# A change to a kernel

A Trainium2 kernel in raw Bass. Each change is traced through the code before it is run; then its result is given, and at the end why.

## The inputs

From the reference program:

~~~python
D_MODEL = 1024
BATCH = 1
SEQ = 256
DEPTH = 2
N_META = 16
HEAD_DIM = 64
N_Q_HEADS = 8
N_KV_HEADS = 2
GROUP = N_Q_HEADS // N_KV_HEADS
ATTN_WIDTH = N_Q_HEADS * HEAD_DIM
KV_WIDTH = N_KV_HEADS * HEAD_DIM
WINDOW = 128
BLOCK = 128
CONV_CH = D_MODEL // 2
CONV_WIDTH = 31
N_BUCKETS = 32
MAX_DISTANCE = 128
D_FF = 2816
N_EXPERTS = 8
TOP_K = 2
D_EXPERT = 1408
N_DENSE = (DEPTH + 1) // 2
N_MOE = DEPTH // 2
ALPHA = (2 * DEPTH) ** 0.25
BETA = (8 * DEPTH) ** -0.25
LN_EPS = 1e-5
Q_END = ATTN_WIDTH
K_END = Q_END + KV_WIDTH
V_END = K_END + KV_WIDTH
GLU_END = V_END + 2 * CONV_CH
GA_END = GLU_END + D_MODEL
GC_END = GA_END + D_MODEL
IN_WIDTH = GC_END
GRID_W = 64
CTX_LEN = 256
N_MIXERS = 2
N_HEADS = 16
HEAD_DIM_2 = D_MODEL // N_HEADS
NA_KH = 8
NA_KW = 16
NA_QCB = NA_KW
NA_KCB = 2 * NA_KW
WA_KV_HEADS = 4
WA_GROUPS = N_HEADS // WA_KV_HEADS
WA_WINDOW = 128
WA_BLOCK = 128
FFN_RES = 0.5
ROPE_BASE = 10000.0
N_MOD = 9
ALPHA_2 = (2 * DEPTH) ** 0.25
NEG_INF = -1e30
def setup_inputs(seed=0):
    out = dict(first_inputs(seed))
    for name, value in second_inputs(seed + 1).items():
        if name != "x":
            out[name + "_2"] = value
    return out
def setup_inputs(seed=0):
    import zlib
    import numpy as np
    out = dict(_drawn_inputs(seed))
    spreads = {}
    factors = {'conv_b': 4.659,
     'conv_ln_g': 14.112,
     'conv_ln_b': 26.286,
     'sinks': 23.664,
     'ctx_2': 121.39,
     'b_mod_2': 7.934,
     'na_rpb_2': 64.0,
     'wa_sinks_2': 143.894,
     'rel_bias': 2.817,
     'c_ctx_2': 3.21}
    for name, (base, spread) in spreads.items():
        noise = np.random.default_rng([zlib.crc32(name.encode()), seed]).standard_normal(out[name].shape)
        drawn = base * np.exp(spread * noise) if base else spread * noise
        out[name] = __import__('jax').numpy.asarray(drawn.astype(out[name].dtype))
    for name, factor in factors.items():
        out[name] = (out[name] * factor).astype(out[name].dtype)
    return out
~~~

## The kernel

This version passes the check below. Parts that the changes do not touch are left out, as marked.

~~~python
import math
from contextlib import ExitStack, nullcontext
import numpy as np
import concourse.bass as bass
import concourse.mybir as mybir
F32 = mybir.dt.float32
F32R = mybir.dt.float32r
U32 = mybir.dt.uint32
ACT = mybir.ActivationFunctionType
ALU = mybir.AluOpType
AX_X = mybir.AxisListType.X
P = 128
D = 1024
KC = D // P
NMETA, SEQ, CTX = 16, 256, 256
L1 = NMETA + SEQ
T2 = SEQ + CTX
# ... lines 18 to 21 left out
HD = 64
SCALE = HD ** -0.5
D_EXP = 1408
KH = D_EXP // P
# ... lines 26 to 29 left out
TAPS = 31
# ... lines 31 to 36 stand in the diff
RAW_SLOTS = 4
# ... lines 38 to 41 left out
U_ROW, U_AT = 320, 48
# ... lines 43 to 49 left out
MOD_STEPS = 2 * 9 * D // 256
MOD_EXPERTS = 6
MOD_PER_EXPERT = MOD_STEPS // MOD_EXPERTS
BW = 400
RPB_R, RPB_C = 15, 31
RPB_LEN = 16 * RPB_R * RPB_C
C_ID, C_PERM, C_COS, C_SIN = 0, 128, 256, 512
C_NAM, C_WAM, C_IOTA, C_END = 768, 832, 1344, 1352
# ... lines 58 to 64 left out
V_BM = V_DW + 2 * KCV * TAPS
# ... lines 66 to 101 left out
    def __init__(self, name, prev, kinds, cols, steps=None):
        self.name, self.prev, self.next, self.kinds, self.cols, self.steps = name, prev, None, kinds, cols, steps
        self.n = len(kinds)
        self.first = self.a0 = self.d0 = 0
        if prev is not None:
            prev.next = self
            self.first, self.a0, self.d0 = prev.first + prev.n, prev.evacs("a"), prev.evacs("d")
        self.p0, self.pieces = self.piece(0, 0), PIECES * self.n
# ... lines 110 to 121 left out
    def evacs(self, kind, s=None):
        d = self.kinds[:s].count("d")
        return self.d0 + d if kind == "d" else self.a0 + len(self.kinds[:s]) - d
# ... lines 125 to 157 left out
    ph = {}
    prev = None
    def add(name, kinds, cols=None, steps=None):
# ... lines 161 to 174 left out
    add_steps("naqkv", "a", linear_steps(eight * 2 + list(range(8, 12)), [LAT] * 8 + [CTXT] * 8 + [BOTH] * 4))
# ... lines 176 to 178 left out
    add_steps("waqkv", "a", linear_steps(list(range(6)) + [4, 5], [LAT] * 6 + [CTXT] * 2))
# ... lines 180 to 184 left out
    def __init__(self, ph, name, half, source, host, first, var, rstd, make):
        self.name, self.half, self.source, self.host, self.first = name, half, ph[source], ph[host], first
        self.q = self.ORDER.index((name, half))
        self.c0 = (LAT, CTXT)[half][0]
        self.t = slice(half * SEQ, half * SEQ + SEQ)
        self.mean, self.centre, self.var, self.rstd, self.make = 0, {0: (0, KC)}, var, rstd, make
        self.squares = {0: (0, 4), 1: (4, KC)}
        self.layer, self.idx = {"b1": (0, 0), "2a0": (0, 3), "2n0": (0, 6), "2b0": (1, 0), "2a1": (1, 3)}[name]
        self.table = ["2a0", "2n0", "2b0", "2a1", "b1"].index(name)
        self.gcol = {"2a0": V_B, "2n0": V_B + 16, "2b0": V_B + 32, "2a1": V_B + 48, "b1": V_LN2 + 16}[name]
    def base(self, c=0):
# ... lines 196 to 208 left out
    last = {n: ph[n].n - KH - KC for n in ("fa0", "fb0", "fa1")}
# ... lines 210 to 215 left out
    def __init__(self, sem):
        self.sem, self.n, self.off = sem, 0, 0
    def inc(self, ins, by=1):
        self.n += by
        ins.then_inc(self.sem, by)
        return ins
    @property
    def value(self):
        return self.n + self.off
def build(nc, ins, out):
    ph = plan()
# ... lines 227 to 232 left out
    ctx = ExitStack()
    with ctx:
        def sb(name, shape, dt=F32, where=None):
            return (where or ctx).enter_context(nc.sbuf_tensor(name, shape, dt))
        def sem(name):
            return ctx.enter_context(nc.semaphore(name))
# ... lines 239 to 245 left out
        UH2, UL2 = [t[:, U_AT:U_AT + KC * T2].rearrange("p (k t) -> p k t", k=KC) for t in (UHF, ULF)]
        TMP = sb("TMP", [P, 4, T2])
# ... lines 248 to 250 left out
        CST = sb("CST", [P, C_END])
        VEC = sb("VEC", [P, V_END])
        MOD = sb("MOD", [P, 2, MOD_STEPS, 2])
# ... lines 254 to 260 left out
        SK2 = sb("SK2", [P, 16])
        NSK1 = sb("NSK1", [P, 2, 8])
        NSK2 = sb("NSK2", [P, 16])
        NM = sb("NM", [P, 8])
        NMX = sb("NMX", [P, 8])
        DEN = sb("DEN", [P, 8])
        ESK = sb("ESK", [P, 8])
        RDEN = sb("RDEN", [P, 8])
# ... lines 269 to 275 left out
        FREE = sb("FREE", [P, 16])
        AB = sb("AB", [P, 5, 2, 2, KC])
# ... lines 278 to 285 left out
        MTILE = [MRAW[:, :], TMP[:, :, :].rearrange("p a b -> p (a b)")]
        SIL, HT = SILHT[:, 0:2, :], SILHT[:, 2:4, :]
# ... lines 288 to 298 stand in the diff
            CONV = sb("CONV", [P, KCV, L1], where=region)
            KZ = sb("KZ", [P, 2, L1], where=region)
# ... lines 301 to 307 left out
            with ExitStack() as sub:
                Q1 = sb("Q1", [P, 5, L1], where=sub)
                B1 = [sb(f"B1_{q}", [P, 8, n], where=sub) for q, n in enumerate((NMETA, NMETA + P, L1))]
# ... lines 311 to 317 stand in the diff
        mod_rows = nc.dram_tensor("mod_rows", (4, 2, MOD_STEPS, 256), F32, kind="Internal").ap()
        na_bias = nc.dram_tensor("na_bias", (8, 2, 64, 2, 2, SEQ), F32, kind="Internal").ap()
        IDENT = CST[:, C_ID:C_ID + P]
# ... lines 321 to 327 left out
        s_pc = sem("s_pc")
# ... lines 329 to 334 left out
        s_eva = sem("s_eva")
        s_evd = sem("s_evd")
        s_ms = sem("s_ms")
        s_uh = sem("s_uh")
        s_ul = sem("s_ul")
# ... lines 340 to 351 left out
        s_dve = sem("s_dve")
        s_sc = sem("s_sc")
        s_sb = sem("s_sb")
        s_ex = sem("s_ex")
        s_tp = sem("s_tp")
        s_pt = sem("s_pt")
        s_pv = sem("s_pv")
        s_o = sem("s_o")
        s_rd = sem("s_rd")
        s_ot = sem("s_ot")
# ... lines 362 to 368 stand in the diff
        s_nb = sem("s_nb")
# ... lines 370 to 388 left out
        s_rope = sem("s_rope")
# ... lines 390 to 403 left out
        U_BEFORE = ["win0", "ffn", "win1", "moe", "fa0", "fa0.1", "naqkv", "naqkv.1", "fb0", "fb0.1", "fa1", "fa1.1",
                    "waqkv", "waqkv.1", "fb1"]
        U_IDX = {n: k for k, n in enumerate(U_BEFORE)}
# ... lines 407 to 413 left out
        LN_BASE, base = {}, 0
# ... lines 415 to 420 left out
        SIL_BASE, base = {}, 0
# ... lines 422 to 424 left out
        HID_BASE, base = {}, 0
# ... lines 426 to 430 left out
        atts = {}
        unit = kvn = its = 0
        for name, nq, groups, inner, values in (
                ("b0", 3, 1, 4, 1), ("b1", 2, 1, 4, 1), ("na", 4, 1, 8, 8), ("wa", 2, 2, 4, 2)):
            a = atts[name] = Att()
# ... lines 436 to 442 stand in the diff
                a.layer = int(name[1])
                a.qts = [(0, NMETA), (NMETA, P), (NMETA + P, P)][-nq:]
                a.keys = [(0, NMETA), (0, NMETA + P), (0, L1)][-nq:]
                a.vt = [(0, NMETA), (NMETA, P), (NMETA + P, P)]
            else:
                a.layer = 0 if name == "na" else 1
# ... lines 449 to 464 stand in the diff
            a.hi = a.qts[-1][0] + a.qts[-1][1]
# ... lines 466 to 469 left out
        def slot_piece(p, t):
            x = PIECES * GATES_FROM + t + PIECE_SLOTS - 1
# ... lines 472 to 482 stand in the diff
            own = ([1, 0] if r == 0 else [2]) if len(a.qts) == 3 else [r]
            units = []
            for x, qt in enumerate(own):
                k0, nk = a.keys[qt]
                at = (0, 0) if x == 0 else (SEQ, 3 * P)
# ... lines 488 to 505 stand in the diff
            t = layer * 72 + idx * KC + c
# ... lines 507 to 537 left out
        def _(sp):
# ... lines 539 to 576 left out
            for i in range(DEPTH):
# ... lines 578 to 583 left out
                else:
                    for s, (_, _, k, _) in enumerate(ph["wo0"].steps[:RAW_SLOTS]):
                        load(ph["wo0"], s, ins["w_o"][0][k])
# ... lines 587 to 598 stand in the diff
                            load(ph["wo0"], s, ins["w_o"][0][k])
# ... lines 600 to 602 left out
            sp.wait_ge(s_ln, LN_BASE["2b1"] + KC)
# ... lines 604 to 606 left out
        def _(pool):
# ... lines 608 to 610 left out
            pool.memset(FREE[:, 0:1], 0.0).then_inc(s_mpc, 2)
            pool.memset(FREE[:, 1:2], 0.0).then_inc(s_mev, 2)
# ... lines 613 to 619 stand in the diff
                for qr in range(4):
                    for h in range(16):
                        src = bass.AP(tensor=rpb_rows.tensor,
                                      offset=h * RPB_R * RPB_C + (7 - qr) * RPB_C + 15,
                                      ap=[[RPB_LEN - 1, 64], [RPB_C, 4], [1, 64]])
                        dst = na_bias[h // 2, qr % 2, :, qr // 2, h % 2, :].rearrange("q (r k) -> q r k", r=4)
                        pool.dma_start(dst, src).then_inc(s_nas, 16)
            def bias_row_copies(layer):
                if layer == 0:
                    pool.wait_ge(s_brow, 4)
# ... lines 630 to 640 stand in the diff
                pool.memset(HPAD[:, :, 0:TAPS - 1], 0.0).then_inc(s_ms, 1)
                pool.wait_ge(s_ms, 4 + i)
                for half in range(2):
                    other = 1 - half
                    pool.memset(KZ[other * HD:other * HD + HD, half, :], 0.0).then_inc(s_zero, 1)
# ... lines 646 to 718 left out
            for c in range(KC):
                if c >= 4:
                    pool.wait_ge(s_ul, KC * U_IDX["fa0"] + c - 3)
                pool.tensor_scalar(TMP[:, c % 4, 0:CTX], H[:, c, L1:TALL], mod(0, 1, c, 1), mod(0, 0, c, 1),
                                   ALU.mult, ALU.add).then_inc(s_um, 1)
            for c in range(KC):
                x = H[:, c, L1:TALL]
                pool.tensor_scalar(x, x, ALPHA, None, ALU.mult).then_inc(s_hnew, 1)
            pool.wait_ge(s_ul, KC * (U_IDX["fa0"] + 1))
# ... lines 728 to 763 stand in the diff
            def piece_product(p, s, h, groups, arrives=None):
# ... lines 765 to 769 left out
                for g, x in order:
                    ps, terms, opens, closes = groups[g]
                    if arrives and g == 0:
                        pe.wait_ge(arrives[0], arrives[1][x])
                    col, mh, ml = terms[x]
# ... lines 775 to 849 left out
            def half_sum(hn, j):
# ... lines 851 to 853 left out
                if j == hn.var:
                    pe.wait_ge(s_s2p, (KC - 1) * (hn.q + 1))
                    pe.matmul(PS[7][:, 0:SEQ], ONES[:, :], TMP[:, 1, hn.t], start=True, stop=True).then_inc(s_hv, 1)
            def turned_pairs(r0, r1):
# ... lines 858 to 865 stand in the diff
                seen = []
                for s, (t, e, k, (c0, n)) in enumerate(p.steps):
# ... lines 868 to 917 left out
            def first_attention(i):
                a, p = atts[f"b{i}"], ph[f"win{i}"]
                def values():
                    pe.wait_ge(s_eva, p.evacs("a", GATES_FROM))
                    pe.wait_ge(s_evd, p.evacs("d", GATES_FROM))
                    pe.wait_ge(s_zero, 4 * (i + 1))
                    for j, (c, nt) in enumerate(a.vt):
                        last = pe.transpose(PS[6][0:nt, j * P:(j + 1) * P], Q1[:, 4, c:c + nt], IDENT)
                    last.then_inc(s_vt, 1)
                def scores(t):
                    if t >= 2:
                        pe.wait_ge(s_ex, a.unit0 + t - 1)
                    for _, it, half, qt, nk, _, at, _ in slot_units(a, t):
                        q0, nq = a.qts[qt]
                        last = pe.matmul(PS[4 + t % 2][0:nq, at:at + nk], Q1[:, it, q0:q0 + nq], KZ[:, half, 0:nk],
                                         start=True, stop=True)
                    last.then_inc(s_sc, 1)
# ... lines 935 to 947 left out
                def times_values(t):
# ... lines 949 to 953 left out
                    for y, (_, _, half, qt, _, tiles, _, to) in enumerate(units):
                        q0, nq = a.qts[qt]
                        for x, j in enumerate(tiles):
                            nt = a.vt[j][1]
# ... lines 958 to 962 left out
                def slot(t):
# ... lines 964 to 969 left out
                    if 0 <= t - 3 < SLOTS:
                        times_values(t - 3)
# ... lines 972 to 1040 stand in the diff
            pe.matmul(PS[6][0:8, 0:BW], RB[:, :], OHT[:, 0:BW], start=True, stop=True).then_inc(s_brow, 1)
# ... lines 1042 to 1073 left out
            in_steps("naqkv")
# ... lines 1075 to 1080 left out
            in_steps("waqkv")
# ... lines 1082 to 1090 left out
        def _(act):
# ... lines 1092 to 1243 left out
            def first_attention(i):
                a = atts[f"b{i}"]
                def values():
                    act.wait_ge(s_vt, a.kv0 + 1)
                    for half in range(2):
                        d = slice(half * HD, half * HD + HD)
                        act.activation(VZ[0:NMETA, half, d], PS[6][0:NMETA, d], ACT.Copy)
                        last = act.activation(VZ[:, half, P:3 * P].rearrange("p (j d) -> p j d", d=P)[:, :, d],
                                              PS[6][:, P:3 * P].rearrange("p (j d) -> p j d", d=P)[:, :, d], ACT.Copy)
                    last.then_inc(s_vs, 1)
                def exps(t):
                    act.wait_ge(s_sb, a.unit0 + t + 1)
                    for b, it, half, qt, nk, _, at, _ in slot_units(a, t):
                        nq = a.qts[qt][1]
                        act.activation(SB1[0:nq, t % 4, at:at + nk], PS[4 + t % 2][0:nq, at:at + nk], ACT.Exp,
                                       bias=NM[0:nq, b:b + 1], accum_out=DEN[0:nq, b:b + 1])
                        last = act.activation(ESK[0:nq, b:b + 1], SK1[0:nq, a.layer, 2 * it + half:2 * it + half + 1], ACT.Exp,
                                              bias=NM[0:nq, b:b + 1])
                    last.then_inc(s_ex, 1)
# ... lines 1263 to 1269 left out
                def copy_turned(t):
                    act.wait_ge(s_tp, a.unit0 + t + 1)
                    for _, _, _, qt, _, tiles, _, to in slot_units(a, t):
                        nq = a.qts[qt][1]
                        last = act.activation(PT1[0:NMETA, t % 2, to:to + nq], PS[6][0:NMETA, to:to + nq], ACT.Copy)
                        if len(tiles) > 1:
                            last = act.activation(PT1[:, t % 2, P:len(tiles) * P], PS[6][:, P:len(tiles) * P], ACT.Copy)
                    last.then_inc(s_pt, 1)
                def slot(t):
# ... lines 1279 to 1286 left out
                    if t >= 6 and t % 4 == 2:
                        it = (t - 6) // 4
                        act.wait_ge(s_pv, a.unit0 + 4 * (it + 1))
                        act.activation(AO[:, it, a.lo:a.hi], PS[7][:, a.lo:a.hi], ACT.Copy).then_inc(s_ao, 1)
# ... lines 1291 to 1354 stand in the diff
            act.wait_ge(s_vec, 16)
            norm("emb", H, H, V_EMB, 0, L1, u=plain_u("win0", 0, L1, "emb"))
            act.wait_ge(s_brow, 2)
            act.activation(BROW[:, 0:BW], PS[6][0:8, 0:BW], ACT.Copy).then_inc(s_brow, 1)
# ... lines 1359 to 1388 left out
                def rounded_out(it0, it1):
                    for it in range(it0, it1):
                        act.wait_ge(s_ao, 4 * i + it + 1)
                        act.activation(UH1[:, it, c0:c0 + n], AO[:, it, c0:c0 + n], ACT.Copy).then_inc(s_ath, 1)
# ... lines 1393 to 1433 left out
            in_steps("naqkv", qkv_copies("naqkv"))
# ... lines 1435 to 1438 left out
            in_steps("waqkv", qkv_copies("waqkv"))
# ... lines 1440 to 1447 left out
        def _(dve):
            own = Tally(s_dve)
# ... lines 1450 to 1466 stand in the diff
                dve.wait_ge(s_hi, p.piece(s, h) + 1)
                dve.tensor_tensor(WL[slot][:, 0:hi - lo], RAW[:, p.raw(s), lo:hi],
                                  WH[slot][:, 0:hi - lo].bitcast(F32), ALU.subtract).then_inc(s_lo, 1)
            def ahead(p, s, pieces=range(PIECES)):
                later = p.step_ahead(s)
# ... lines 1472 to 1643 left out
            def first_attention(i):
# ... lines 1645 to 1654 left out
                def biased(t):
                    dve.wait_ge(s_sc, a.unit0 + t + 1)
                    units = slot_units(a, t)
                    for _, it, half, qt, nk, _, at, _ in units:
                        nq = a.qts[qt][1]
                        ps = PS[4 + t % 2][0:nq, at:at + nk]
# ... lines 1661 to 1670 left out
                    last.then_inc(s_sb, 1)
                return normalised, biased
            def rotated(r0, r1):
# ... lines 1674 to 1743 stand in the diff
# ... lines 1744 to 1880 left out
    both = np.stack([g, u], 2).reshape(e, KC, P, 2, KH, P)
# ... lines 1882 to 1956 left out
~~~

## The check

Each version is built for the chip and then run in the instruction-level simulator with its race detector on. The run must end, and the outputs must be finite and agree with the reference within bounds. A version can fail by a data race, a semaphore race, a deadlock, NaN or inf, wrong values, a read of memory that it has not written, or a refusal by the build. The simulator fills memory that was never written with NaN and refuses most reads of bytes that still belong to an earlier tile. The race detector takes semaphore waits and drains, with what follows from them, as order. Queue order serves between TensorE's matmuls and transposes, except in the row-tile case below; on another engine it does not order a compute instruction's write after an earlier compute instruction's read, whatever the distance. It also counts as data races, when nothing orders them, two engines on one PSUM bank and 32-partition quadrant, reads included; two matmuls from different row tiles of one tiling mode into one bank and quadrant; and two Pool instructions in which different Q7 cores both read or both write the same 16 partitions, the cores being counted from each operand's start partition. A wait on an engine's compute instruction covers its earlier compute instructions. Most reads of SBUF or PSUM bytes last written under another tensor's name are refused, padding included.

## Change 1, to the kernel above

~~~diff
--- before.py
+++ after.py
@@ -31,6 +31,7 @@
 GATES_FROM = 7
 ROPE = [8, 9, 0, 1, 2, 3, 4, 5, 6, 7]
 ROPE_STEPS = {5: (0, 2), 6: (2, 4), 7: (4, 6)}
+ROPE_EARLY = 6
 SLOTS = 16
 NBUCK = 32
 NEG = -1e30
@@ -288,11 +289,9 @@
         CBB = [t[:, :].rearrange("p (t e c) -> p t e c", t=2, e=2) for t in (STD, RSTD)]
         with ExitStack() as region:
             QKV = sb("QKV", [P, 24, T2], where=region)
-            NB = sb("NB", [P, 2, 2, SEQ], where=region)
-            QS2 = sb("QS2", [P, 2, T2], where=region)
             SB2 = sb("SB2", [P, 4, T2], where=region)
-            PT2 = sb("PT2", [P, 2, T2], where=region)
-            OS2 = sb("OS2", [P, 4, P], where=region)
+            PT2 = sb("PT2", [P, 4, T2], where=region)
+            OS2 = sb("OS2", [P, 2, 4, P], where=region)
         with ExitStack() as region:
             SG = sb("SG", [P, 16, L1], where=region)
             HPAD = sb("HPAD", [P, KCV, TAPS - 1 + L1], where=region)
@@ -311,7 +310,8 @@
             with ExitStack() as sub:
                 MIXH = sb("MIXH", [P, KC, U_ROW], F32R, sub)
                 MIXL = sb("MIXL", [P, KC, U_ROW], F32R, sub)
-        PS = [ctx.enter_context(nc.psum_tensor(f"PS{b}", [P, 512], F32)) for b in range(8)]
+        PSA = ctx.enter_context(nc.psum_tensor("PS", [P, 8, 512], F32))
+        PS = [PSA[:, b, :] for b in range(8)]
         bias_row = nc.dram_tensor("bias_row", (8, 1, 2 * BW), F32, kind="Internal").ap()
         bias_rows = nc.dram_tensor("bias_rows", (8, P, 2 * BW), F32, kind="Internal").ap()
         rpb_rows = nc.dram_tensor("rpb_rows", (64, RPB_LEN), F32, kind="Internal").ap()
@@ -362,7 +362,6 @@
         s_ath = sem("s_ath")
         s_atl = sem("s_atl")
         s_zero = sem("s_zero")
-        s_stq = sem("s_stq")
         s_vt = sem("s_vt")
         s_vs = sem("s_vs")
         s_nbd = [sem(f"s_nbd{h}") for h in range(2)]
@@ -436,7 +435,7 @@
             a.name, a.groups, a.inner, a.values = name, groups, inner, values
             a.units = 2 * nq
             a.unit0, a.it0, a.kv0 = unit, its, kvn
-            unit += SLOTS if name[0] == "b" else a.units * groups * inner
+            unit += SLOTS if name[0] == "b" else nq * groups * inner
             its += groups * inner
             kvn += values
             if name[0] == "b":
@@ -449,16 +448,11 @@
                 a.qts = [(0, P), (P, P), (2 * P, P), (3 * P, P)][:nq]
                 a.keys = [(0, T2), (0, T2), (SEQ, CTX), (SEQ, CTX)][:nq]
                 a.vt = [(j * P, P) for j in range(4)]
-                a.qs, a.sbf, a.pt, a.os = QS2, SB2, PT2, OS2
                 first_v = 16 if name == "na" else 10
-                a.vsrc = a.vdst = [QKV[:, first_v + v, :] for v in range(values)]
-                if name == "na":
-                    a.keysof = lambda it, grp, c0, n: QKV[:, bass.ds(8 + it, 1), c0:c0 + n].rearrange("p a t -> p (a t)")
-                    a.valuesof = lambda it, grp, nt, col: QKV[0:nt, bass.ds(16 + it, 1), col:col + HD]\
-                        .rearrange("p a t -> p (a t)")
-                else:
-                    a.keysof = lambda it, grp, c0, n: QKV[:, 8 + grp, c0:c0 + n]
-                    a.valuesof = lambda it, grp, nt, col: QKV[0:nt, 10 + grp, col:col + HD]
+                a.vsrc = [QKV[:, first_v + v, :] for v in range(values)]
+                a.chunk = (lambda it: it) if name == "na" else (lambda it: it // 4)
+                a.key0, a.value0 = 8, first_v
+                a.total = nq * groups * inner
                 a.uh, a.ul = UH2, UL2
             a.sink = name != "na"
             a.lo = a.qts[0][0]
@@ -472,11 +466,9 @@
             return (p, *divmod(x, PIECES)) if x < p.pieces else (p.next, *divmod(x - p.pieces, PIECES))
         def multiplied(eng, p, s):
             eng.wait_ge(s_pc, p.piece(s, PIECES - 1) + 1)
-        def unit_of(a, u):
-            half, qt = divmod(u, len(a.qts))
+        def seen_by(a, qt):
             k0, nk = a.keys[qt]
-            tiles = [j for j, (c, n) in enumerate(a.vt) if c >= k0 and c + n <= k0 + nk]
-            return half, qt, k0, nk, tiles
+            return k0, nk, [j for j, (c, n) in enumerate(a.vt) if c >= k0 and c + n <= k0 + nk]
         def slot_units(a, t):
             it, r = divmod(t, 4)
             half, r = divmod(r, 2)
@@ -488,18 +480,14 @@
                 tiles = [j for j, (c, n) in enumerate(a.vt) if c + n <= nk]
                 units.append((2 * (t % 4) + x, it, half, qt, nk, tiles) + at)
             return units
-        def freed(a, it, u, ring):
-            base = a.unit0 + it * a.units
-            if u >= ring:
-                return base + u - ring + 1
-            return base - a.units + max(v for v in range(a.units) if v % ring == u) + 1
-        def later_unit(a, it, u, more):
-            if u < a.units:
-                return it, u
-            return (it + 1, u - a.units) if more else None
-        def reach(eng, sm, value):
-            if not (isinstance(value, int) and value <= 0):
-                eng.wait_ge(sm, value)
+        def value_at(a, v):
+            return len(a.qts) * (v - 2) + 3
+        def out_at(a, it):
+            return len(a.qts) * (it + 1) + 1
+        def turned_bank(r):
+            return PS[1 + 2 * (r % 2)][:, 0:SEQ] if r < ROPE_EARLY else PS[7][:, SEQ:T2]
+        def window_bias_of(it):
+            return TMP[:, 2 * (it % 2):2 * (it % 2) + 2, :]
         def vec(col, n=1):
             return VEC[:, col:col + n]
         def mod(layer, idx, c, s):
@@ -587,12 +575,12 @@
                 if i == 0:
                     a = atts["na"]
                     sp.wait_ge(s_nas, 16 * 64)
-                    sp.wait_ge(s_pc, ph["naqkv"].p0)
-                    with sp.Fori(0, a.inner) as it:
-                        for half in range(2):
-                            sp.wait_ge(s_sb, a.unit0 + it * a.units - a.units + half * len(a.qts) + 2)
-                            sp.dma_start(NB[:, :, half, :], na_bias[it][:, :, :, half, :].rearrange("r q a k -> (r q) a k"))\
-                                .then_inc(s_nbd[half], 16)
+                    sp.wait_ge(s_ul, KC * (U_IDX["naqkv.1"] + 1))
+                    for it in range(a.inner):
+                        if it >= 2:
+                            sp.wait_ge(s_sb, a.unit0 + len(a.qts) * (it - 2) + 2)
+                        sp.dma_start(window_bias_of(it), na_bias[it].rearrange("r q a h k -> (r q) a (h k)"))\
+                            .then_inc(s_nbd[it % 2], 16)
                 if i == 0:
                     for s, (_, _, k, _) in enumerate(ph["wo0"].steps):
                         if s >= RAW_SLOTS:
@@ -613,7 +601,6 @@
             pool.memset(FREE[:, 2:3], 0.0).then_inc(s_mr[0], 16)
             pool.memset(FREE[:, 3:4], 0.0).then_inc(s_mr[1], 16)
             pool.memset(FREE[:, 4:5], 0.0).then_inc(s_ot, 8)
-            pool.memset(FREE[:, 5:6], 0.0).then_inc(s_stq, 16)
             def window_bias():
                 pool.dma_start(rpb_rows, ins["na_rpb"].to_broadcast([64, RPB_LEN])).then_inc(s_rpb, 16)
                 pool.wait_ge(s_rpb, 16)
@@ -630,11 +617,6 @@
                     pool.dma_start(bias_row.rearrange("h a w -> h (a w)"), BROW[:, :]).then_inc(s_browd, 16)
                     pool.wait_ge(s_browd, 16)
                     pool.dma_start(bias_rows, bias_row.to_broadcast([8, P, 2 * BW])).then_inc(s_browd, 16)
-            def stage_queries(a, it, half, src, c0, n):
-                reach(pool, s_sc, a.unit0 + it * a.units - (0 if half else a.units // 2))
-                r = slice(HD * half, HD * half + HD)
-                pool.tensor_copy(a.qs[r, half, 0:n], src[r, bass.ds(it, 1), c0:c0 + n]
-                                 .rearrange("p a t -> p (a t)")).then_inc(s_stq, 1)
             for i in range(DEPTH):
                 if i == 1:
                     pool.wait_ge(s_pc, ph["win1"].p0)
@@ -728,36 +710,13 @@
             two_halves("b1")
             two_halves("2a0")
             a = atts["na"]
-            pool.wait_ge(s_evd, ph["naqkv"].d0)
-            pool.wait_ge(s_stq, 2 * a.it0)
-            pool.memset(QS2[:, :, :], 0.0).then_inc(s_zero, 1)
-            pool.wait_ge(s_eva, ph["naqkv"].evacs("a"))
-            pool.wait_ge(s_zero, 9)
-            with pool.Fori(0, a.inner) as it:
-                for half in range(2):
-                    pool.wait_ge(s_nbd[half], (it + 1) * 16)
-                    pool.wait_ge(s_stq, 2 * (a.it0 + it) + half)
-                    mask = CST[:, C_NAM:C_NAM + 64].rearrange("p (a k) -> p a k", a=1).to_broadcast([P, 4, 64])
-                    for qt in range(2):
-                        nbv = NB[:, qt, half, :].rearrange("p (r k) -> p r k", r=4)
-                        last = pool.tensor_tensor(nbv, nbv, mask, ALU.add)
-                    last.then_inc(s_nb, 1)
-                    pool.wait_ge(s_nb, 2 * it + half + 1)
-                    stage_queries(a, it, half, QKV, 0, T2)
-            pool.wait_ge(s_stq, 2 * atts["wa"].it0)
+            mask = CST[:, C_NAM:C_NAM + 64].rearrange("p (a k) -> p a k", a=1).to_broadcast([P, 16, 64])
+            for it in range(a.inner):
+                pool.wait_ge(s_nbd[it % 2], 16 * (it // 2 + 1))
+                nbv = window_bias_of(it).rearrange("p a (r k) -> p (a r) k", k=64)
+                pool.tensor_tensor(nbv, nbv, mask, ALU.add).then_inc(s_nb, 1)
             for name in ("2n0", "2b0", "2a1"):
                 two_halves(name)
-            a = atts["wa"]
-            pool.wait_ge(s_evd, ph["waqkv"].d0)
-            pool.wait_ge(s_stq, 2 * a.it0)
-            pool.memset(QS2[:, :, :], 0.0).then_inc(s_zero, 1)
-            pool.wait_ge(s_zero, 10)
-            for grp in range(a.groups):
-                pool.wait_ge(s_rope, (6, 10)[grp])
-                with pool.Fori(0, a.inner) as i:
-                    for half in range(2):
-                        stage_queries(a, i + grp * a.inner, half, QKV, 0, SEQ)
-            pool.wait_ge(s_stq, 2 * (a.it0 + a.groups * a.inner))
             modulate("fb1", "2n1", 1, 6, SEQ)
         @block.tensor
         def _(pe):
@@ -858,8 +817,8 @@
                 for r in range(r0, r1):
                     pe.wait_ge(s_eva, ph["waqkv"].evacs("a", ROPE[r] // 2 + 1))
                     if r >= 2:
-                        pe.wait_ge(s_rope, r - 1)
-                    pe.matmul(PS[1 + 2 * (r % 2)][:, 0:SEQ], CST[:, C_PERM:C_PERM + P], QKV[:, ROPE[r], 0:SEQ],
+                        pe.wait_ge(s_rope, r - 1 if r < ROPE_EARLY else r)
+                    pe.matmul(turned_bank(r), CST[:, C_PERM:C_PERM + P], QKV[:, ROPE[r], 0:SEQ],
                               start=True, stop=True).then_inc(s_rsw, 1)
             def in_steps(name):
                 p = ph[name]
@@ -972,69 +931,80 @@
                 return slot
             def attention(name):
                 a = atts[name]
-                def values():
-                    for v, src in enumerate(a.vsrc):
-                        if v >= 2:
-                            pe.wait_ge(s_vs, a.kv0 + v - 1)
-                        for j, (c, nt) in enumerate(a.vt):
-                            last = pe.transpose(PS[3 + v % 2][0:nt, j * P:(j + 1) * P], src[:, c:c + nt], IDENT)
-                        last.then_inc(s_vt, 1)
-                def scores(it, u, grp):
-                    half, qt, k0, nk, _ = unit_of(a, u)
-                    q0, nq = a.qts[qt]
-                    if qt == 0:
-                        pe.wait_ge(s_stq, 2 * (a.it0 + it) + half + 1)
-                    reach(pe, s_ex, freed(a, it, u, 3))
-                    pe.matmul(PS[u % 3][0:nq, 0:nk], a.qs[:, half, q0:q0 + nq], a.keysof(it, grp, k0, nk),
-                              start=True, stop=True).then_inc(s_sc, 1)
-                def turn(it, u):
-                    half, qt, k0, nk, tiles = unit_of(a, u)
-                    nq = a.qts[qt][1]
-                    pe.wait_ge(s_ex, a.unit0 + it * a.units + u + 1)
-                    reach(pe, s_pt, freed(a, it, u, 2))
-                    for x, j in enumerate(tiles):
-                        c, nt = a.vt[j]
-                        last = pe.transpose(PS[3 + u % 2][0:nt, x * P:x * P + nq],
-                                            a.sbf[0:nq, u % 4, c - k0:c - k0 + nt], IDENT[0:nq, 0:nq])
+                n = len(a.qts)
+                def value(v):
+                    if v < 2:
+                        bank = PS[4 + v]
+                    else:
+                        bank = PS[7]
+                        pe.wait_ge(s_atl, a.it0 + v - 2)
+                    for j, (c, nt) in enumerate(a.vt):
+                        last = pe.transpose(bank[:, j * P:(j + 1) * P], a.vsrc[v][:, c:c + nt], IDENT)
+                    last.then_inc(s_vt, 1)
+                def scores(g):
+                    it, qt = divmod(g, n)
+                    k0, nk, _ = seen_by(a, qt)
+                    if g >= 2:
+                        pe.wait_ge(s_ex, a.unit0 + g - 1)
+                    if name == "wa" and qt == 0 and it >= 4:
+                        pe.wait_ge(s_rope, ROPE_EARLY + it - 3)
+                    for half in range(2):
+                        r = slice(HD * half, HD * half + HD)
+                        last = pe.matmul(PS[2 * (g % 2) + half][:, 0:nk], QKV[r, it, qt * P:(qt + 1) * P],
+                                         QKV[r, a.key0 + a.chunk(it), k0:k0 + nk], start=True, stop=True)
+                    last.then_inc(s_sc, 1)
+                def turn(g):
+                    k0, nk, tiles = seen_by(a, g % n)
+                    pe.wait_ge(s_ex, a.unit0 + g + 1)
+                    if g:
+                        pe.wait_ge(s_pt, a.unit0 + g)
+                    else:
+                        pe.wait_ge(s_vs, a.kv0 + 2)
+                    for half in range(2):
+                        for x, j in enumerate(tiles):
+                            c = a.vt[j][0] - k0
+                            last = pe.transpose(PS[4 + half][:, x * P:(x + 1) * P], SB2[:, 2 * (g % 2) + half, c:c + P], IDENT)
                     last.then_inc(s_tp, 1)
-                def times_values(it, u, grp):
-                    half, qt, k0, nk, tiles = unit_of(a, u)
-                    nq = a.qts[qt][1]
-                    reach(pe, s_o, freed(a, it, u, 2))
-                    pe.wait_ge(s_pt, a.unit0 + it * a.units + u + 1)
-                    for x, j in enumerate(tiles):
-                        nt = a.vt[j][1]
-                        last = pe.matmul(PS[5 + u % 2][0:nq, 0:HD], a.pt[0:nt, u % 2, x * P:x * P + nq],
-                                         a.valuesof(it, grp, nt, j * P + HD * half),
-                                         start=(x == 0), stop=(x == len(tiles) - 1))
+                def times_values(g):
+                    it, qt = divmod(g, n)
+                    _, _, tiles = seen_by(a, qt)
+                    pe.wait_ge(s_pt, a.unit0 + g + 1)
+                    pe.wait_ge(s_vs, a.kv0 + a.chunk(it) + 1)
+                    if g >= 2:
+                        pe.wait_ge(s_o, a.unit0 + g - 1)
+                    for half in range(2):
+                        out = PS[6][:, P * (g % 2) + HD * half:P * (g % 2) + HD * half + HD]
+                        for x, j in enumerate(tiles):
+                            last = pe.matmul(out, PT2[:, 2 * (g % 2) + half, x * P:(x + 1) * P],
+                                             QKV[:, a.value0 + a.chunk(it), j * P + HD * half:j * P + HD * half + HD],
+                                             start=(x == 0), stop=(x == len(tiles) - 1))
                     last.then_inc(s_pv, 1)
-                def pair(i, grp, more):
-                    it = i + grp * a.inner
-                    for u in range(a.units):
-                        if u:
-                            turn(it, u)
-                        later = later_unit(a, it, u + 3, more)
-                        if later:
-                            scores(*later, grp)
-                        times_values(it, u, grp)
-                    if more:
-                        turn(it + 1, 0)
-                    pe.wait_ge(s_o, a.unit0 + it * a.units + a.units)
-                    reach(pe, s_atl, a.it0 + it)
-                    for q, (q0, nq) in enumerate(a.qts):
-                        last = pe.transpose(PS[7][:, q0:q0 + nq], a.os[0:nq, q, :], IDENT[0:nq, 0:nq])
+                def out_turned(it):
+                    pe.wait_ge(s_o, a.unit0 + n * (it + 1))
+                    pe.wait_ge(s_atl, a.it0 + it)
+                    pe.wait_ge(s_vs, a.kv0 + min(it + 3, a.values))
+                    for qt in range(n):
+                        last = pe.transpose(PS[7][:, qt * P:(qt + 1) * P], OS2[:, it % 2, qt, :], IDENT)
                     last.then_inc(s_ot, 1)
-                values()
-                pe.wait_ge(s_vs, a.kv0 + a.values)
-                for grp in range(a.groups):
-                    if grp:
-                        turned_pairs(6, 10)
-                    for u in range(3):
-                        scores(grp * a.inner, u, grp)
-                    turn(grp * a.inner, 0)
-                    with pe.Fori(0, a.inner - 1) as i:
-                        pair(i, grp, True)
-                    pair(a.inner - 1, grp, False)
+                scores(0)
+                value(0)
+                value(1)
+                scores(1)
+                for g in range(a.total + 2):
+                    if g + 2 < a.total:
+                        scores(g + 2)
+                    if g < a.total:
+                        turn(g)
+                    if 1 <= g <= a.total:
+                        times_values(g - 1)
+                    if name == "wa" and ROPE_EARLY + g < len(ROPE):
+                        turned_pairs(ROPE_EARLY + g, ROPE_EARLY + g + 1)
+                    for v in range(2, a.values):
+                        if g == value_at(a, v):
+                            value(v)
+                    for it in range(a.total // n):
+                        if g == out_at(a, it):
+                            out_turned(it)
             pe.wait_ge(s_ms, 3)
             norm("emb", H, ONES, 0, L1, s_x, lambda c: 16)
             pe.wait_ge(s_btab, 16 * 3)
@@ -1291,64 +1261,47 @@
                 return slot
             def attention(name):
                 a = atts[name]
-                def exps(it, u):
-                    half, qt, k0, nk, _ = unit_of(a, u)
-                    nq = a.qts[qt][1]
-                    b = u % 4
-                    reach(act, s_o, freed(a, it, u, 4))
-                    act.wait_ge(s_sb, a.unit0 + it * a.units + u + 1)
-                    last = act.activation(a.sbf[0:nq, b, 0:nk], PS[u % 3][0:nq, 0:nk], ACT.Exp, bias=NM[0:nq, b:b + 1],
-                                          accum_out=DEN[0:nq, b:b + 1])
+                n = len(a.qts)
+                def exps(g):
+                    it, qt = divmod(g, n)
+                    _, nk, _ = seen_by(a, qt)
+                    act.wait_ge(s_sb, a.unit0 + g + 1)
+                    for half in range(2):
+                        b = 2 * (g % 2) + half
+                        last = act.activation(SB2[:, b, 0:nk], PS[b][:, 0:nk], ACT.Exp, bias=NM[:, b:b + 1],
+                                              accum_out=DEN[:, b:b + 1])
                     if a.sink:
-                        c = 2 * it + half
-                        col = SK2[:, bass.ds(c, 1)]
-                        last = act.activation(ESK[0:nq, b:b + 1], col[0:nq, :], ACT.Exp, bias=NM[0:nq, b:b + 1])
+                        b = 2 * (g % 2)
+                        last = act.activation(ESK[:, b:b + 2], ESK[:, b:b + 2], ACT.Exp)
                     last.then_inc(s_ex, 1)
-                def copy_turned(it, u):
-                    half, qt, k0, nk, tiles = unit_of(a, u)
-                    nq = a.qts[qt][1]
-                    reach(act, s_pv, freed(a, it, u, 2))
-                    act.wait_ge(s_tp, a.unit0 + it * a.units + u + 1)
-                    if nq == P and all(a.vt[j][1] == P for j in tiles):
-                        act.activation(a.pt[:, u % 2, 0:len(tiles) * P], PS[3 + u % 2][:, 0:len(tiles) * P],
-                                       ACT.Copy).then_inc(s_pt, 1)
-                    else:
-                        for x, j in enumerate(tiles):
-                            nt = a.vt[j][1]
-                            last = act.activation(a.pt[0:nt, u % 2, x * P:x * P + nq],
-                                                  PS[3 + u % 2][0:nt, x * P:x * P + nq], ACT.Copy)
-                        last.then_inc(s_pt, 1)
-                def values():
-                    for v, dst in enumerate(a.vdst):
-                        act.wait_ge(s_vt, a.kv0 + v + 1)
-                        if all(nt == P for _, nt in a.vt):
-                            last = act.activation(dst, PS[3 + v % 2][:, :], ACT.Copy)
-                        else:
-                            for j, (c, nt) in enumerate(a.vt):
-                                last = act.activation(dst[0:nt, j * P:(j + 1) * P], PS[3 + v % 2][0:nt, j * P:(j + 1) * P],
-                                                      ACT.Copy)
-                        last.then_inc(s_vs, 1)
-                def pair(i, grp, more):
-                    it = i + grp * a.inner
-                    for u in range(a.units):
-                        if u:
-                            copy_turned(it, u)
-                        later = later_unit(a, it, u + 2, more)
-                        if later:
-                            exps(*later)
-                    if more:
-                        copy_turned(it + 1, 0)
+                def copy_turned(g):
+                    _, nk, _ = seen_by(a, g % n)
+                    act.wait_ge(s_tp, a.unit0 + g + 1)
+                    if g >= 2:
+                        act.wait_ge(s_pv, a.unit0 + g - 1)
+                    for half in range(2):
+                        last = act.activation(PT2[:, 2 * (g % 2) + half, 0:nk], PS[4 + half][:, 0:nk], ACT.Copy)
+                    last.then_inc(s_pt, 1)
+                def value(v):
+                    act.wait_ge(s_vt, a.kv0 + v + 1)
+                    act.activation(a.vsrc[v], PS[4 + v if v < 2 else 7], ACT.Copy).then_inc(s_vs, 1)
+                def rounded_out(it):
                     act.wait_ge(s_ot, a.it0 + it + 1)
-                    act.activation(a.uh[:, bass.ds(it, 1), a.lo:a.hi].rearrange("p a t -> p (a t)"),
-                                   PS[7][:, a.lo:a.hi], ACT.Copy).then_inc(s_ath, 1)
-                values()
-                for grp in range(a.groups):
-                    for u in range(2):
-                        exps(grp * a.inner, u)
-                    copy_turned(grp * a.inner, 0)
-                    with act.Fori(0, a.inner - 1) as i:
-                        pair(i, grp, True)
-                    pair(a.inner - 1, grp, False)
+                    act.activation(UH2[:, it, 0:n * P], PS[7][:, 0:n * P], ACT.Copy).then_inc(s_ath, 1)
+                value(0)
+                value(1)
+                exps(0)
+                for g in range(a.total + 3):
+                    if 1 <= g <= a.total:
+                        copy_turned(g - 1)
+                    if g + 1 < a.total:
+                        exps(g + 1)
+                    for v in range(2, a.values):
+                        if g == value_at(a, v) + 1:
+                            value(v)
+                    for it in range(a.total // n):
+                        if g == out_at(a, it) + 1:
+                            rounded_out(it)
             for s in range(AHEAD):
                 for h in range(PIECES):
                     high(ph["win0"], s, h)
@@ -1450,17 +1403,6 @@
             def link(ins):
                 own.inc(ins)
                 dve.wait_ge(s_dve, own.value)
-            class looped:
-                def __init__(self, i, n_iter, per):
-                    self.i, self.n_iter, self.per = i, n_iter, per
-                def __enter__(self):
-                    self.n0 = own.n
-                    own.off = 0 if isinstance(self.i, int) else self.i * self.per
-                def __exit__(self, *a):
-                    assert own.n - self.n0 == self.per, (own.n - self.n0, self.per)
-                    own.off = 0
-                    if not isinstance(self.i, int):
-                        own.n = self.n0 + self.per * self.n_iter
             def low(p, s, h):
                 lo, hi = bounds(p, s, h)
                 slot = p.piece_slot(s, h)
@@ -1674,70 +1616,70 @@
                 for r in range(r0, r1):
                     dve.wait_ge(s_rsw, r + 1)
                     x, t = QKV[:, ROPE[r], 0:SEQ], TMP[:, r % 2, 0:SEQ]
-                    own.inc(dve.tensor_tensor(t, PS[1 + 2 * (r % 2)][:, 0:SEQ], CST[:, C_SIN:C_SIN + SEQ], ALU.mult))
+                    own.inc(dve.tensor_tensor(t, turned_bank(r), CST[:, C_SIN:C_SIN + SEQ], ALU.mult))
                     link(dve.tensor_tensor(x, x, CST[:, C_COS:C_COS + SEQ], ALU.mult))
                     dve.tensor_tensor(x, x, t, ALU.add).then_inc(s_rope, 1)
             def attention(name):
                 a = atts[name]
-                def has_bias(u):
-                    return unit_of(a, u)[3] == T2
-                def biased(it, u):
-                    half, qt, k0, nk, _ = unit_of(a, u)
-                    q0, nq = a.qts[qt]
-                    b = u % 4
-                    reach(dve, s_ex, freed(a, it, u, 4))
-                    dve.wait_ge(s_sc, a.unit0 + it * a.units + u + 1)
-                    ps = PS[u % 3]
-                    if has_bias(u):
-                        n = SEQ
+                n = len(a.qts)
+                inverse = {}
+                def biased(g):
+                    it, qt = divmod(g, n)
+                    _, nk, _ = seen_by(a, qt)
+                    b = 2 * (g % 2)
+                    dve.wait_ge(s_sc, a.unit0 + g + 1)
+                    both = PSA[:, b:b + 2, 0:nk]
+                    if nk == T2:
                         if name == "na":
-                            bias = NB[:, qt, half, :]
+                            bias = window_bias_of(it)[:, qt, :].rearrange("p (h k) -> p h k", h=2)
                             if qt == 0:
-                                dve.wait_ge(s_nb, 2 * it + half + 1)
+                                dve.wait_ge(s_nb, it + 1)
                         else:
-                            bias = CST[:, C_WAM + SEQ * qt:C_WAM + SEQ * (qt + 1)]
-                        link(dve.tensor_tensor(ps[0:nq, 0:n], ps[0:nq, 0:n], bias, ALU.add))
+                            bias = CST[:, C_WAM + SEQ * qt:C_WAM + SEQ * (qt + 1)].rearrange("p (h k) -> p h k", h=1)\
+                                .to_broadcast([P, 2, SEQ])
+                        near = PSA[:, b:b + 2, 0:SEQ]
+                        link(dve.tensor_tensor(near, near, bias, ALU.add))
                     if a.sink:
-                        link(dve.tensor_reduce(NMX[0:nq, b:b + 1], ps[0:nq, 0:nk], AX_X, ALU.max, negate=True))
-                        nsk = NSK2[:, bass.ds(2 * it + half, 1)]
-                        dve.tensor_tensor(NM[0:nq, b:b + 1], NMX[0:nq, b:b + 1], nsk[0:nq, :], ALU.min).then_inc(s_sb, 1)
+                        link(dve.tensor_reduce(NMX[:, b:b + 2], both, AX_X, ALU.max, negate=True))
+                        link(dve.tensor_tensor(NM[:, b:b + 2], NMX[:, b:b + 2], NSK2[:, 2 * it:2 * it + 2], ALU.min))
+                        dve.tensor_tensor(ESK[:, b:b + 2], NM[:, b:b + 2], SK2[:, 2 * it:2 * it + 2], ALU.add).then_inc(s_sb, 1)
                     else:
-                        dve.tensor_reduce(NM[0:nq, b:b + 1], ps[0:nq, 0:nk], AX_X, ALU.max,
-                                          negate=True).then_inc(s_sb, 1)
-                def scaled(it, u):
-                    half, qt, k0, nk, _ = unit_of(a, u)
-                    nq = a.qts[qt][1]
-                    b = u % 4
+                        dve.tensor_reduce(NM[:, b:b + 2], both, AX_X, ALU.max, negate=True).then_inc(s_sb, 1)
+                def inverted(g):
+                    b = 2 * (g % 2)
+                    dve.wait_ge(s_ex, a.unit0 + g + 1)
                     if a.sink:
-                        link(dve.tensor_tensor(DEN[0:nq, b:b + 1], DEN[0:nq, b:b + 1], ESK[0:nq, b:b + 1], ALU.add))
-                    link(dve.reciprocal(RDEN[0:nq, b:b + 1], DEN[0:nq, b:b + 1]))
-                    dve.wait_ge(s_pv, a.unit0 + it * a.units + u + 1)
-                    dve.tensor_scalar(a.os[0:nq, qt, HD * half:HD * half + HD], PS[5 + u % 2][0:nq, 0:HD],
-                                      RDEN[0:nq, b:b + 1], None, ALU.mult).then_inc(s_o, 1)
-                def pair(i, grp, more):
-                    it = i + grp * a.inner
-                    reach(dve, s_ot, a.it0 + it)
-                    for u in range(a.units):
-                        later = later_unit(a, it, u + 3, more)
-                        if later:
-                            biased(*later)
-                        dve.wait_ge(s_ex, a.unit0 + it * a.units + u + 1)
-                        scaled(it, u)
+                        link(dve.tensor_tensor(DEN[:, b:b + 2], DEN[:, b:b + 2], ESK[:, b:b + 2], ALU.add))
+                    own.inc(dve.reciprocal(RDEN[:, b:b + 2], DEN[:, b:b + 2]))
+                    inverse[g] = own.value
+                def scaled(g):
+                    it, qt = divmod(g, n)
+                    b = 2 * (g % 2)
+                    dve.wait_ge(s_dve, inverse[g])
+                    dve.wait_ge(s_pv, a.unit0 + g + 1)
+                    if qt == 0 and it >= 2:
+                        dve.wait_ge(s_ot, a.it0 + it - 1)
+                    dve.tensor_tensor(OS2[:, it % 2, qt, :].rearrange("p (h d) -> p h d", h=2),
+                                      PS[6][:, P * (g % 2):P * (g % 2) + P].rearrange("p (h d) -> p h d", h=2),
+                                      RDEN[:, b:b + 2].rearrange("p (h d) -> p h d", d=1).to_broadcast([P, 2, HD]),
+                                      ALU.mult).then_inc(s_o, 1)
+                def rest_out(it):
                     dve.wait_ge(s_ath, a.it0 + it + 1)
-                    uu = slice(a.lo, a.hi)
-                    dve.tensor_tensor(a.ul[:, bass.ds(it, 1), uu].rearrange("p a t -> p (a t)"),
-                                      PS[7][:, a.lo:a.hi],
-                                      a.uh[:, bass.ds(it, 1), uu].rearrange("p a t -> p (a t)").bitcast(F32),
+                    dve.tensor_tensor(UL2[:, it, 0:n * P], PS[7][:, 0:n * P], UH2[:, it, 0:n * P].bitcast(F32),
                                       ALU.subtract).then_inc(s_atl, 1)
-                per = sum(has_bias(u) + 1 + 2 * a.sink for u in range(a.units))
-                for grp in range(a.groups):
-                    if grp:
-                        rotated(6, 10)
-                    for u in range(3):
-                        biased(grp * a.inner, u)
-                    with dve.Fori(0, a.inner - 1) as i, looped(i, a.inner - 1, per):
-                        pair(i, grp, True)
-                    pair(a.inner - 1, grp, False)
+                biased(0)
+                for g in range(a.total + 3):
+                    if g + 1 < a.total:
+                        biased(g + 1)
+                    if g < a.total:
+                        inverted(g)
+                    if 1 <= g <= a.total:
+                        scaled(g - 1)
+                    if name == "wa" and ROPE_EARLY + g < len(ROPE):
+                        rotated(ROPE_EARLY + g, ROPE_EARLY + g + 1)
+                    for it in range(a.total // n):
+                        if g == out_at(a, it) + 1:
+                            rest_out(it)
             def conv(layer, c0, n, lo, hi):
                 for w in range(lo, hi):
                     for c in range(KCV):
~~~

### Trace

1. Hunks in order.
- `ROPE_EARLY = 6` is added.
- NB and QS2 go. PT2 becomes [P,4,T2] and OS2 becomes [P,2,4,P].
- One PSUM tensor PSA replaces eight, with `PS[b] = PSA[:, b, :]`.
- `s_stq` goes.
- Units become nq·groups·inner: na 32, wa 16.
- The `Att` fields change to `vsrc`, `chunk`, `key0`, `value0` and `total`.
- The helpers `value_at`, `out_at`, `turned_bank` and `window_bias_of` appear. The last puts the bias in TMP.
- SP loads the bias into TMP halves, counted by `s_nbd[it % 2]`.
- Pool drops query staging and adds the mask in TMP.
- PE uses banks 0-3 for scores, 4-5 for values 0 and 1 and then for turned weights, 6 for products and 7 for the later values and outputs.
- ACT and DVE follow the same unrolled order. `looped` goes.

2. Space and views. Per partition, NB (4096 bytes) and QS2 (4096) leave, PT2 gains 4096 and OS2 gains 2048, so the region shrinks. PSA is 8·512·4 = 16 KiB per partition, the whole of PSUM, and bank b starts at 2 KiB·b. In `PS[4 + v if v < 2 else 7]` the index parses as (4+v) or 7, which matches PE. `near` and `both` span two banks, which VectorE may read. Each DVE instruction has at most one PSUM tensor input: `scaled` takes PS[6] and the SBUF operand RDEN. These operands look legal.

3. Do the loops reach the end? For na, n=4 and total=32. PE runs g=0..33, and `out_at(7)` = 33. ACT and DVE run g=0..34 and perform the last output copy at 34. For wa, n=2 and total=16: `out_at(7)` = 17 is inside PE's 0..17, and 18 is inside the others' 0..18. Values 2..7 of na come at g=3,7,...,23, with ACT one trip later. `out_turned(0)` at g=5 wants `kv0 + 3`, and value 2 was copied at ACT trip 4. `out_turned(5)` at 25 wants kv0+8, and value 7 was turned at 23. `value(3)` wants `s_atl >= it0+1`, which DVE gives at trip 6, before PE's 7 needs it. No cycle shows here.

4. Bias in TMP. `window_bias_of(0)` is TMP rows 0-1 and `window_bias_of(1)` is rows 2-3. The load of it=2 waits for `s_sb >= unit0+2`, so biased(0) and biased(1), the only T2-wide readers of head pair 0, have finished. Counts on `s_nbd[0]` are 16, 32, ..., and one load at a time is in flight on each. The layout "(r q) a (h k)" matches the DVE view with h=2. Every other user of TMP around naqkv is in lines left out, so nothing is claimed about them.

5. Score banks. `scores(g)` writes banks 2(g%2) and 2(g%2)+1 after `s_ex >= unit0+g-1`, which is exps(g-2) complete. That exps came after biased(g-2), so both readers have finished. Half 0 contracts partitions 0-63 and half 1 partitions 64-127; they are different row tiles, but each half has its own bank. The pair does not collide.

6. Turned banks 4 and 5. `turn(g)` waits for `s_pt >= unit0+g`, so copy_turned(g-1) has read both banks. For g=0 it waits for `kv0 + 2`, so both value copies are out. PT2 is overwritten by copy_turned(g) after `s_pv >= unit0+g-1`, which is times_values(g-2). Both directions are guarded.

7. Bank 6 now holds both parities: `out = PS[6][:, P * (g % 2) + HD * half:...]`. Formerly the results alternated between PS[5] and PS[6]. Is the DVE read of unit g-1 ordered against PE's write of unit g? The PE wait is `if g >= 2: pe.wait_ge(s_o, a.unit0 + g - 1)`, which covers scaled(g-2) and not scaled(g-1). The reader has `dve.wait_ge(s_pv, a.unit0 + g + 1)`, which orders it only after its own product.

8. Run the first units of na.
- PE trip 1: scores(3), turn(1), times_values(0) into columns 0-127 of bank 6.
- PE trip 2: scores(4) waits for s_ex ≥ unit0+3. turn(2) waits for s_ex ≥ unit0+3 and s_pt ≥ unit0+2. times_values(1) waits for s_pt ≥ unit0+2 and for a value copy, with no `s_o` wait at all since g=1. It writes columns 128-255 of bank 6.
- DVE trip 1: biased(2), inverted(1), then scaled(0), which reads columns 0-127 of bank 6.

The deepest DVE point that PE has seen is through exps(2), which waits for `s_sb >= unit0+3`, that is biased(2). That is issued before scaled(0), so it does not cover it. copy_turned(1) on ACT waits only for PE's turn(1) at s_tp. Nothing links scaled(0) with times_values(1).

9. Could a transitive route close a middle trip? For g=10, times_values(10) waits for `s_o >= unit0+9` (scaled(8)). turn(11) brings exps(11) and so biased(11), issued in DVE trip 10 ahead of scaled(9). scaled(9) remains open. An out_turned wait covers only the end of a head pair: out_turned(0) at PE trip 5 follows times_values(4) in that trip, too late for the scaled(3)/times_values(4) pair. The columns differ, but the bank and all four quadrants are the same. The Trainium skill's PSUM page says TensorE writing and VectorE reading one bank and quadrant at once collide even on disjoint columns. The check counts this as a data race.

10. Same-engine reuse of RDEN. inverted(2) writes `RDEN[:, 0:2]` in DVE trip 2, and scaled(0) read it in trip 1. biased(3) for na has nk=256 and no sink, hence no `link` in between. The wait on s_ex for unit 2 goes back only to biased(2), before scaled(0), and `s_sc` for unit 3 goes back to scores(3), which is older still. A write after an earlier read on DVE is therefore open too, another data race of the same kind. For wa the links in biased cover it.

11. Remaining counts. `s_ot` starts at 8 and na has it0=8, so `it0+it+1` fits. ESK is rewritten by biased(g) only after inverted(g-2), whose addition was linked. UH2 and UL2 get `0:n * P`, which matches `a.lo:a.hi` for both layers. Turned pairs 6-9 for wa use bank 7 columns 256-511, while `out_turned` and `rest_out` of head pair 0 use columns 0-255. PE's turned_pairs(8) at trip 2 waits for s_rope 8 and so alternates with its own reader, and turned_pairs(9) at trip 3 precedes out_turned(0). Its reader, rotated(9) in DVE trip 3, precedes scaled(3), but out_turned(0) waits only for scaled(1), so this is a further possible overlap.

12. Weighing. The arithmetic, loop ends and bank ownership elsewhere hold up, and no printed line suggests a refused build, a stall or stale values first. The forecast is a data race in the na attention: times_values(1) on PE against scaled(0) on DVE in bank 6, unordered by any semaphore chain on every schedule, with the RDEN overwrite behind it.

Verdict before the run: it fails with a data race (chance of passing: 4 in 100).

### Result

The version failed with a data race.

~~~text
PsumBankConflict: PSUM bank conflict (core 0): DVE READ(PS) and the earlier PE WRITE(PS) both use PSUM bank 6, partitions 0-31, and nothing orders them: the earlier instruction is PE instruction #15498 and engine DVE is only synchronized with PE instructions through #15486.
Prior Instruction I-19120 :  PE Matmult out=[dt.float32@PS_set+3264:[[4096, 128], [1, 64]]] in=[dt.float32@QKV_set+8384:[[12288, 128], [1, 64]], dt.float32@PT2_set+1664:[[2048, 128], [1, 128]]] start_tensor_calc=False stop_tensor_calc=False tile_size=(128, 128) tile_position=(0, 0) 
Current Instruction I-40086 : DVE TensorTensor wait:S[s_pv]>=33 out=[dt.float32@OS2_set:[[1024, 128], [1, 128]]] in=[dt.float32@PS_set+3072:[[4096, 128], [1, 128]], dt.float32@RDEN_set:[[8, 128], [1, 2], [0, 64]]] op=AluOpType.mult  update:S[s_o]++1
~~~

## Trying a fix

Steps 7 to 9 found it: PE #15498, writing PS_set+3264, is times_values(1), half 1, in bank 6; DVE I-40086, s_pv>=33, is scaled(0) there. The product must wait for scaled(g-1). Steps 10 and 11 name like slips, mended too: RDEN, and bank 7 under rotated(9).

~~~diff
--- before.py
+++ after.py
@@ -971,6 +971,6 @@
                     pe.wait_ge(s_pt, a.unit0 + g + 1)
                     pe.wait_ge(s_vs, a.kv0 + a.chunk(it) + 1)
-                    if g >= 2:
-                        pe.wait_ge(s_o, a.unit0 + g - 1)
+                    if g:
+                        pe.wait_ge(s_o, a.unit0 + g)
                     for half in range(2):
                         out = PS[6][:, P * (g % 2) + HD * half:P * (g % 2) + HD * half + HD]
@@ -984,4 +984,6 @@
                     pe.wait_ge(s_atl, a.it0 + it)
                     pe.wait_ge(s_vs, a.kv0 + min(it + 3, a.values))
+                    if name == "wa":
+                        pe.wait_ge(s_rope, len(ROPE))
                     for qt in range(n):
                         last = pe.transpose(PS[7][:, qt * P:(qt + 1) * P], OS2[:, it % 2, qt, :], IDENT)
@@ -1651,4 +1653,6 @@
                     if a.sink:
                         link(dve.tensor_tensor(DEN[:, b:b + 2], DEN[:, b:b + 2], ESK[:, b:b + 2], ALU.add))
+                    if g >= 2:
+                        dve.wait_ge(s_o, a.unit0 + g - 1)
                     own.inc(dve.reciprocal(RDEN[:, b:b + 2], DEN[:, b:b + 2]))
                     inverse[g] = own.value
~~~

Bank 6 now alternates strictly: scaled(g-1) needs only times_values(g-1), scores(g+1) and exps(g), all issued before times_values(g), so no cycle arises. inverted(g) waits for scaled(g-2), issued one trip earlier. out_turned(0) of wa waits for rotated(9), whose needs precede it on PE. No space changes. The main risk is an ordering in left-out lines, around TMP or the start of wa, that this fault hid; a pass is likelier than not. Chance of passing: 75 in 100.

The patched version passed the check.

The run confirms the three hunks together, in the simulator and not on a chip; no run tested the `RDEN` or `s_rope` wait alone. The patch cures the fault and gives up the overlap of `times_values(g)` with `scaled(g-1)`. Where a `link` follows `scaled(g-2)`, the `RDEN` wait is redundant. The forecast's "needs only" is false: `scaled(g-1)` also depends on `s_nb` and `s_ot`.

## Why change 1 failed

The deciding rule is in the check's statement and on the Trainium skill's PSUM page: a bank and quadrant collide even at disjoint columns. Before the change, `PS[5 + u % 2]` alternated banks, so a wait two units back sufficed. A chip would be harmed whenever the accesses overlap: the page measures `PSUM_COLLISION` and wrong reads.

The trace in hindsight. The verdict before the run, a data race in bank 6, was right. Steps 7 and 8 decided it and hold; step 12's claim that bank ownership elsewhere holds up is false, since step 11's overlap in bank 7 is real.

Step 10's `RDEN` overwrite in na is real under the check's queue rule; the patched version closes it with `dve.wait_ge(s_o, a.unit0 + g - 1)` before the reciprocal. Step 11's overlap, `rotated(9)` against wa's `out_turned(0)`, is closed there by `pe.wait_ge(s_rope, len(ROPE))`. The failing run stopped at bank 6, so neither was reported. Step 10's last sentence misses wa's last unit: no `biased` comes between `scaled(13)` and `inverted(15)`, and the `link` on `DEN` inside `inverted` covers that reuse.

Step 4 left TMP's other users open. Some of them are printed, such as the read of `TMP[:, 1, hn.t]` in `half_sum`, but the lines that place and order them are largely left out. The pass of the patched version, which does not touch them, settles that, and the start of wa that the try named as a risk, for the simulator only.

To carry over. When a change puts results that alternated between two PSUM banks into column halves of one bank, recheck the writer's wait: one that covers the reader two units back must now cover the reader of the previous unit, since disjoint columns do not prevent a collision where both accesses use the same 32-partition quadrant of that bank.
